# A change to a kernel

A Trainium2 kernel in Tile for eight cores. Each change is traced through the code before it is run; then its result is given, and at the end why.

## The inputs

From the reference program:

~~~python
D_MODEL = 1024
BATCH = 1
SEQ = 128
DEPTH = 1
DEC_BATCH = 1
DEC_SEQ = 2048
PAST_LEN = 256
GRID_W = 64
MIX_WIDTH = D_MODEL
POOL_WINDOWS = (2, 4, 8, 16)
POOL_WIDTH = MIX_WIDTH // 4
POOL_GROUP = POOL_WIDTH // len(POOL_WINDOWS)
ATTN_WIDTH = MIX_WIDTH - POOL_WIDTH
N_HEADS = 6
HEAD_DIM = ATTN_WIDTH // (2 * N_HEADS)
V_DIM = 2 * HEAD_DIM
IN_WIDTH = POOL_WIDTH + 3 * ATTN_WIDTH
N_EXPERTS = 16
CAPACITY_FACTOR = 2
D_EXPERT = D_MODEL
ROPE_BASE = 10000.0
EPS = 1e-6
Q_BLOCK = 128
kernel_name = "hybrid_pool_diffattn_ec_moe_diffusion_step"
_drawn_inputs = setup_float32
def setup_float32(seed: int = 0) -> dict:
    key = jax.random.key(0)
    ks = jax.random.split(key, 32)
    f32 = jnp.float32
    nrm = lambda k, shape, s: jax.random.normal(k, shape, f32) * s
    D = D_MODEL
    return {
        "x_prompt": nrm(ks[0], (BATCH, SEQ, D), 1.0),
        "x_sample": nrm(ks[1], (DEC_BATCH, DEC_SEQ, D), 1.0),
        "cache_k": nrm(ks[2], (DEC_BATCH, DEPTH, PAST_LEN, N_HEADS, 2, HEAD_DIM), 1.0),
        "cache_v": nrm(ks[3], (DEC_BATCH, DEPTH, PAST_LEN, N_HEADS, V_DIM), 1.0),
        "c": nrm(ks[4], (DEC_BATCH, D), 1.0),
        "c_ctx": nrm(ks[5], (D,), 1.0),
        "norm1_g": 1.0 + nrm(ks[6], (DEPTH, D), 0.02),
        "norm2_g": 1.0 + nrm(ks[7], (DEPTH, D), 0.02),
        "w_ada": nrm(ks[8], (DEPTH, D, 6 * D), 0.5 * D ** -0.5),
        "b_ada": nrm(ks[9], (DEPTH, 6 * D), 0.02),
        "w_in": nrm(ks[10], (DEPTH, D, IN_WIDTH), D ** -0.5),
        "q_norm_g": 1.0 + nrm(ks[11], (DEPTH, HEAD_DIM), 0.02),
        "k_norm_g": 1.0 + nrm(ks[12], (DEPTH, HEAD_DIM), 0.02),
        "lambda_q1": nrm(ks[13], (DEPTH, HEAD_DIM), 0.1),
        "lambda_k1": nrm(ks[14], (DEPTH, HEAD_DIM), 0.1),
        "lambda_q2": nrm(ks[15], (DEPTH, HEAD_DIM), 0.1),
        "lambda_k2": nrm(ks[16], (DEPTH, HEAD_DIM), 0.1),
        "subln_g": 1.0 + nrm(ks[17], (DEPTH, V_DIM), 0.02),
        "w_pool": nrm(ks[18], (DEPTH, len(POOL_WINDOWS), POOL_GROUP, POOL_GROUP), POOL_GROUP ** -0.5),
        "pool_scale": 1.0 + nrm(ks[19], (DEPTH, POOL_WIDTH), 0.1),
        "w_out": nrm(ks[20], (DEPTH, MIX_WIDTH, D), MIX_WIDTH ** -0.5),
        "w_router": nrm(ks[21], (DEPTH, D, N_EXPERTS), D ** -0.5),
        "w_gate": nrm(ks[22], (DEPTH, N_EXPERTS, D, D_EXPERT), D ** -0.5),
        "w_up": nrm(ks[23], (DEPTH, N_EXPERTS, D, D_EXPERT), D ** -0.5),
        "w_down": nrm(ks[24], (DEPTH, N_EXPERTS, D_EXPERT, D), D_EXPERT ** -0.5),
    }
def setup_float32(seed=0):
    import zlib
    import numpy as np
    out = dict(_drawn_inputs(seed))
    spreads = {}
    factors = {'cache_k': 6.348,
     'cache_v': 5.296,
     'norm1_g': 2.875,
     'norm2_g': 8.0,
     'q_norm_g': 8.0,
     'k_norm_g': 3.16,
     'lambda_q1': 8.0,
     'lambda_k1': 8.0,
     'lambda_q2': 8.0,
     'lambda_k2': 8.0,
     'subln_g': 8.0,
     'pool_scale': 4.328}
    for name, (base, spread) in spreads.items():
        noise = np.random.default_rng([zlib.crc32(name.encode()), seed]).standard_normal(out[name].shape)
        drawn = base * np.exp(spread * noise) if base else spread * noise
        out[name] = __import__('jax').numpy.asarray(drawn.astype(out[name].dtype))
    for name, factor in factors.items():
        out[name] = (out[name] * factor).astype(out[name].dtype)
    return out
def setup_inputs():
    return {k: jnp.asarray(v).astype(jnp.bfloat16) for k, v in setup_float32(0).items()}
~~~

## The kernel

This version passes the check below. Parts that the changes do not touch are left out, as marked.

~~~python
import math
import numpy as np
import concourse.bass as bass
from concourse import mybir
from concourse.libnrt import ArmIdentity, get_dma_mask_from_physical
from concourse.kernels.custom_comms.mesh import (
    tile_mesh_allgather_device,
    tile_mesh_reducescatter_device,
)
BF = mybir.dt.bfloat16
F16 = mybir.dt.float16
F32 = mybir.dt.float32
I32 = mybir.dt.int32
U32 = mybir.dt.uint32
AF = mybir.ActivationFunctionType
OP = mybir.AluOpType
AX = mybir.AxisListType
ALL8 = [list(range(8))]
CORE = ("core_a", "core_b", "hbm")
EPS = 1e-6
NT = 272
LAM0 = 0.8 - 0.6
def input_shard_spec():
    return {
        "w_ada": (None, None, CORE),
        "b_ada": (None, CORE),
        "w_gate": (None, CORE, None, None),
        "w_up": (None, CORE, None, None),
        "w_down": (None, CORE, None, None),
    }
def _consts():
# ... lines 32 to 63 left out
    def pool_mat(T, w):
        left = w // 2
        right = w - 1 - left
        tt = np.arange(T)
        lo = np.maximum(tt - left, 0)
        hi = np.minimum(tt + right, T - 1) + 1
        m = np.zeros((T, T), np.float32)
        for i in range(T):
            m[i, lo[i] : hi[i]] = 1.0 / (hi[i] - lo[i])
            m[i, i] -= 1.0
        return m
# ... lines 75 to 105 left out
    c["tri"] = (p[:, None] < p[None, :]).astype(np.float16)
    c["iota"] = np.broadcast_to(np.arange(256, dtype=np.float16)[None], (128, 256)).copy()
    tv = np.zeros((128, 17, 3), np.float32)
    for cc in range(16):
# ... lines 110 to 120 left out
def kernel(tc, ins, outs):
    nc = tc.nc
    pid = nc.partition_id()
    V, S, P, G, Y = nc.vector, nc.scalar, nc.tensor, nc.gpsimd, nc.sync
    CN = {k: nc.inline_tensor(v, name="cst_" + k) for k, v in _consts().items()}
    modall = nc.dram_tensor("modall", [8, 2, 768], F32)
    h2all = nc.dram_tensor("h2all", [8 * NT, 1024], BF)
    affall = nc.dram_tensor("affall", [8, 16, NT], F32)
    yds = [nc.dram_tensor("yds%d" % h, [2048, 256], BF) for h in range(4)]
    ydp = [nc.dram_tensor("ydp%d" % h, [128, 256], BF) for h in range(4)]
    def bcast(ap1d, n, parts=128):
        return ap1d.rearrange("(o n) -> o n", o=1).broadcast_to([parts, n])
    S.preload_act_table_set("natural_log_exp_and_others")
    base = tc.alloc_tile_pool(name="base", bufs=1, side="left")
    def cload(name, shape, dt, pool=base, eng=None):
        t = pool.tile(shape, dt, name="t_" + name)
        (eng or Y).dma_start(out=t[:], in_=CN[name][:])
        return t
    kv = tc.alloc_tile_pool(name="kv", bufs=1, side="right")
    ph1 = tc.alloc_tile_pool(name="ph1", bufs=1, side="right")
    wk1 = tc.alloc_tile_pool(name="wk1", bufs=2, side="right")
    px_ = tc.alloc_tile_pool(name="pmix", bufs=1, side="left")
    xkp = tc.alloc_tile_pool(name="xkp", bufs=1, side="left")
    mo1 = tc.alloc_tile_pool(name="modp", bufs=1, side="left")
    cc2 = mo1.tile([128, 2, 8], BF, name="cc2")
    Y.dma_start(out=cc2[:, 0, :], in_=ins["c"][0, :].rearrange("(p j) -> p j", j=8))
    Y.dma_start(out=cc2[:, 1, :], in_=ins["c_ctx"][:].rearrange("(p j) -> p j", j=8))
    wada = mo1.tile([128, 8, 768], BF, name="wada")
# ... lines 149 to 151 left out
    bada = mo1.tile([2, 768], BF, name="bada")
    S.dma_start(out=bada[:], in_=bcast(ins["b_ada"][0, :], 768, 2))
    xt = base.tile([128, 3, 1024], BF, name="xt")
    xs_in = ins["x_sample"][0]
    xp_in = ins["x_prompt"][0]
    cmat = base.tile([128, 3, 128], F16, name="cmat")
    S.dma_start(out=cmat[:], in_=CN["cmat"][:])
    S.dma_start(out=xt[:, 0:2, :], in_=xs_in[bass.ds(pid * 256, 256), :].rearrange("(c p) d -> p c d", p=128))
    S.dma_start(out=xt[0:16, 2, :], in_=xp_in[bass.ds(pid * 16, 16), :])
# ... lines 161 to 168 left out
    rowt = ph1.tile([24, 128], BF, name="rowt")
    G.memset(rowt[:], 0.0)
    S.dma_start(out=rowt[0:8, :], in_=ins["norm1_g"][0, :].rearrange("(j p) -> j p", p=128))
    for k, nme in ((8, "q_norm_g"), (9, "k_norm_g")):
        S.dma_start(out=rowt[k : k + 1, :].rearrange("o (h d) -> o h d", h=2), in_=ins[nme][0:1, :].rearrange("o (h d) -> o h d", h=1).broadcast_to([1, 2, 64]))
    S.dma_start(out=rowt[10:11, :], in_=ins["subln_g"][0:1, :])
    S.dma_start(out=rowt[16:24, :], in_=ins["norm2_g"][0, :].rearrange("(j p) -> j p", p=128))
    S.dma_start(out=rowt[11:13, :], in_=ins["pool_scale"][0, :].rearrange("(j p) -> j p", p=128))
    win = ph1.tile([128, 8, 2560], BF, name="win")
# ... lines 178 to 180 left out
    rope = ph1.tile([128, 2, NT], F32, name="rope")
# ... lines 182 to 185 left out
    KT = kv.tile([128, 8, 12, NT], F16, name="KT")
    KC = kv.tile([128, 12, 256], F16, name="KC")
    VS = kv.tile([128, 8, 2, 6, 130], F16, name="VS")
    VC = kv.tile([128, 2, 6, 130], F16, name="VC")
    VP = kv.tile([128, 6, 130], F16, name="VP")
    QA = kv.tile([128, 12 * NT + 16], F16, name="QA")
    QA3 = QA[:, 0 : 12 * NT].rearrange("p (i t) -> p i t", t=NT)
    mixT = base.tile([128, 8, NT], F16, name="mixT")
    eps = base.tile([128, 1], F32, name="eps")
    V.memset(eps[:], EPS)
    ps = tc.alloc_tile_pool(name="ps1", bufs=2, space=bass.MemoryType.PSUM)
    modr = ph1.tile([16, 768], F32, name="modr")
    with tc.high_priority():
        sc = mo1.tile([128, 2, 8], F16, name="sc")
        se = mo1.tile([128, 2, 8], F32, name="se")
# ... lines 201 to 204 left out
        mrow = mo1.tile([2, 768], F32, name="mrow")
        pm0 = ps.tile([128, 512], F32, name="z", bufs=4)
        pm1 = ps.tile([128, 512], F32, name="ssq")
# ... lines 208 to 214 left out
    ph2 = tc.alloc_tile_pool(name="ph2", bufs=1, side="left")
    ss = base.tile([128, 4], F32, name="ss")
    rstd = base.tile([128, 4], F32, name="rstd")
    NR = (128, 128, 48)
    diags = []
    G.memset(ss[:], 1.0)
    for ch in range(3):
        n = NR[ch]
        jk = wk1.tile([128, 1024], BF, name="jk", bufs=1)
# ... lines 224 to 226 left out
    for ch in range(3):
        n = NR[ch]
        dg = ph1.tile([128, 128], F16, name="dg%d" % ch)
        V.tensor_scalar(dg[:n], ident[:n], rstd[:n, ch : ch + 1], None, OP.mult)
        diags.append(dg)
    xnT = xkp.tile([128, 8, 304], F32, name="xk", tag="xk")
    for j in range(8):
        px = ps.tile([128, 512], F32, name="rot")
# ... lines 235 to 237 left out
        if j % 2:
            S.copy(xnT[:, j, :], px[:, 0:304])
        else:
            V.tensor_copy(xnT[:, j, :], px[:, 0:304])
    prow = ps.tile([128, 1024], BF, name="ssq")
    identb = ph1.tile([128, 128], BF, name="identb")
    G.tensor_copy(identb[:], ident)
    P.transpose(prow[:, 0:24], rowt[:], identb[0:24, 0:24])
    cols = base.tile([128, 24], F32, name="cols")
# ... lines 247 to 251 left out
    pmc = ps.tile([128, 512], F32, name="ssq")
    for i in range(6):
        P.transpose(pmc[:, i * 16 : i * 16 + 16], modr[:, i * 128 : i * 128 + 128], ident32[0:16, 0:16])
    modc = ph1.tile([128, 2, 8, 6], F32, name="modc")
    modf = modc[:].rearrange("p s r i -> p s (r i)")
    s1 = ph1.tile([128, 2, 8], F32, name="s1")
    hT = ph1.tile([128, 8, 304], F16, name="hT")
    with tc.high_priority():
# ... lines 260 to 262 left out
        for j in range(8):
            if j % 2 == 0:
                S.activation(hT[:, j, 0:256], xnT[:, j, 0:256], AF.Identity, scale=s1[:, 0, j : j + 1], bias=modf[:, 0, j : j + 1])
            else:
                V.tensor_scalar(hT[:, j, 0:256], xnT[:, j, 0:256], s1[:, 0, j : j + 1], modf[:, 0, j : j + 1], OP.mult, OP.add)
        for E, a, b, s in ((G, 256, 288, 1), (V, 288, 304, 0)):
# ... lines 269 to 272 left out
    m2c = base.tile([128, 2, 8], F32, name="m2c")
    sh2c = base.tile([128, 2, 8], F32, name="sh2c")
# ... lines 275 to 277 left out
    cosg = ph1.tile([128, 2, NT], F32, name="cosg")
    sinq = ph1.tile([128, NT], F32, name="sinq")
    rotg = ph1.tile([128, 2, 128], F16, name="rotg")
# ... lines 281 to 285 left out
    bands = px_.tile([128, 4, 2, 256], F16, name="bands")
    bandc = px_.tile([48, 4, NT], F16, name="bandc")
    wpb = px_.tile([128, 2, 128], BF, name="wpb")
    pt = px_.tile([128, 3, 256], F16, name="pt")
    ck = ph2.tile([128, 2, 768], BF, name="ck")
    cv = ph2.tile([128, 2, 768], BF, name="cv")
    lamv = ph2.tile([1, 4, 64], BF, name="lamv")
# ... lines 293 to 295 left out
    for r in range(4, 8):
        kz = V.memset(KT[64:128, r : r + 1].rearrange("p r i t -> p (r i t)").bitcast(F32), 0.0)
        tc.add_manual_dep(
# ... lines 299 to 315 left out
    kob = xkp.tile([128, 8, 304], F32, name="kob", tag="xk")
    kown = kob[0:64].rearrange("p a b -> p (a b)").bitcast(F16)[:, 0 : 12 * NT].rearrange("p (i t) -> p i t", t=NT)
    vown = ph2.tile([128, 2, 6, 130], F16, name="vown")
    vpo = ph2.tile([16, 6, 130], F16, name="vpo")
# ... lines 320 to 322 left out
    def cache_k():
        for c in range(2):
            for q in range(2):
                pk = ps.tile([128, 1024], BF, name="z", bufs=4)
                for i in range(6):
                    P.transpose(pk[0:64, i * 128 : i * 128 + 128], ck[:, c, (6 * q + i) * 64 : (6 * q + i) * 64 + 64], identb[:])
                (S.copy if q else V.tensor_copy)(KC[0:64, 6 * q : 6 * q + 6, c * 128 : c * 128 + 128], pk[0:64, 0:768].rearrange("p (i t) -> p i t", i=6))
    st = {}
    def qk_a(m):
        z = ps.tile([128, 512], F32, name="z", bufs=4)
        for j in range(8):
            P.matmul(z[:, 0:NT], win[:, j, 256 + m * 128 : 384 + m * 128], hT[:, j, 0:NT], start=(j == 0), stop=(j == 7))
        sq = wk1.tile([128, NT], F16, name="sq")
        S.activation(sq[:], z[:, 0:NT], AF.Square, scale=1.0 / 16)
        st[m] = (z, sq)
    def qk_b(m):
        z, sq = st[m]
        w = 1 if m >= 6 else 0
        pm = ps.tile([128, 512], F32, name="ssq")
        P.matmul(pm[:, 0:NT], blk4, sq[:], start=True, stop=True)
        rs = wk1.tile([128, NT], F32, name="rs")
        S.activation(rs[:], pm[:, 0:NT], AF.Ln, bias=eps[:])
        S.activation(rs[:], rs[:], AF.Exp, scale=-0.5)
        zn = wk1.tile([128, NT], F16, name="zn")
        V.tensor_tensor(zn[:], z[:, 0:NT], rs[:], OP.mult)
        t1 = wk1.tile([128, NT], F16, name="t1")
        G.tensor_tensor(t1[:], zn[:], cosg[:, w], OP.mult)
        st[m] = (zn, t1)
    def qk_c(m):
        zn, t1 = st.pop(m)
        isk = m >= 6
        h = m % 6
        pr = ps.tile([128, 512], F32, name="rot")
        P.matmul(pr[:, 0:NT], rotg[:, 1 if isk else 0], zn[:], start=True, stop=True)
        t2 = wk1.tile([128, NT], F16, name="t2")
        V.tensor_tensor(t2[:], pr[:, 0:NT], rope[:, 1] if isk else sinq[:], OP.mult)
        dst = kown if isk else QA3
        for n in range(2):
            V.tensor_tensor(dst[0:64, 2 * h + n, :], t1[64 * n : 64 * n + 64], t2[64 * n : 64 * n + 64], OP.add)
    def qk_chunks(ms, after={}):
        k = len(ms)
        for x in range(k + 2):
            if x < k:
                qk_a(ms[x])
            if 1 <= x <= k:
                qk_b(ms[x - 1])
            if x >= 2:
                qk_c(ms[x - 2])
                after.get(ms[x - 2], lambda: None)()
    def v_part(ch):
        n = NR[ch]
        a = ch * 128
        pv = ps.tile([128, 512], F32, name="z", bufs=4)
        for j in range(8):
            P.matmul(pv[:n], hT[:, j, a : a + n], win[:, j, 1792:2304], start=(j == 0), stop=(j == 7))
        pw = ps.tile([128, 512], F32, name="z", bufs=4)
        for j in range(8):
            P.matmul(pw[:n, 0:256], hT[:, j, a : a + n], win[:, j, 2304:2560], start=(j == 0), stop=(j == 7))
        dv = vown[:, ch] if ch < 2 else vpo[:]
        n = 128 if ch < 2 else 16
        S.copy(dv[:, 0:4, 0:128], pv[0:n].rearrange("p (h d) -> p h d", d=128))
        S.copy(dv[:, 4:6, 0:128], pw[0:n, 0:256].rearrange("p (h d) -> p h d", d=128))
    def p_part(ch):
        n = NR[ch]
        a = ch * 128
        pp = ps2.tile([128, 512], F32, name="s2")
        for j in range(8):
            P.matmul(pp[:n, 0:256], hT[:, j, a : a + n], win[:, j, 0:256], start=(j == 0), stop=(j == 7))
        S.copy(pt[:n, ch, :], pp[:n, 0:256])
    VSf = VS[:].rearrange("p r c h d -> p r (c h d)")
    VPf = VP[:].rearrange("p h d -> p (h d)")
    def pass1(h):
        late = None
        for qc in range(2):
            mx = px_.tile([128, 2, 5], F32, name="mx", bufs=3)
            for b in range(5):
                w = 512 if b < 4 else 256
                for n in range(2):
                    i = 2 * h + n
                    s1p = ps2.tile([128, 512], F32, name="s1")
                    rhs = KT[:, 2 * b : 2 * b + 2, i, 0:256] if b < 4 else KC[:, i, :]
                    P.matmul(s1p[:, 0:w], QA3[:, i, qc * 128 : qc * 128 + 128], rhs, start=True, stop=True)
                    V.reduce_max(mx[:, n, b : b + 1], s1p[:, 0:w], AX.X)
# ... lines 406 to 408 left out
            nm = px_.tile([128, 2], F16, name="nm", bufs=3)
            V.tensor_reduce(nm[:], mx[:], AX.X, OP.max, negate=True)
            def late(qc=qc, nm=nm):
                mp = ps2.tile([128, 512], F32, name="s1")
                for n in range(2):
                    P.matmul(mp[64:65, n * 128 : n * 128 + 128], nm[:, n : n + 1], ident, start=True, stop=True, skip_group_check=True)
                V.tensor_copy(QA3[64:65, 2 * h : 2 * h + 2, qc * 128 : qc * 128 + 128], mp[64:65, 0:256].rearrange("p (n q) -> p n q", n=2))
# ... lines 416 to 419 left out
    with tc.collective(replica_groups=ALL8, shared_outs=[KT[0:64], VSf, VPf], sems=4) as cc:
        ik = []
        def send_k(g):
            hs = slice(6 * g, 6 * g + 6)
            ik.append(cc.remote_dma_broadcast_einops(KT[0:64, :, hs], kown[:, hs], remote_sem=cc.sems[g], repeat="R p h t -> S p R h t"))
        iv = []
        def send_v():
            v_part(1)
            iv.append(cc.remote_dma_broadcast_einops(VSf, vown[:].rearrange("p c h d -> p (c h d)"), remote_sem=cc.sems[2], repeat="R p f -> S p R f"))
# ... lines 429 to 432 left out
        ps1 = tc.alloc_tile_pool(name="psA", bufs=1, space=bass.MemoryType.PSUM)
        ps2 = tc.alloc_tile_pool(name="psB", bufs=3, space=bass.MemoryType.PSUM)
        i2 = cc.remote_dma_broadcast_einops(VPf, vpo[:].rearrange("p h d -> p (h d)"), remote_sem=cc.sems[3], repeat="R p f -> S (R p) f")
        for g in range(2):
            cc.wait_inc(cc.sems[g], ik[g], acquire=[KT[0:64, :, 6 * g : 6 * g + 6]])
        p1 = pass1(0)
        for ch in range(3):
# ... lines 440 to 444 left out
        lt = ph2.tile([1, 2, 64], F32, name="lt")
        G.tensor_tensor(lt[:, 0], lamv[:, 0], lamv[:, 1], OP.mult)
        G.tensor_tensor(lt[:, 1], lamv[:, 2], lamv[:, 3], OP.mult)
        le = ph2.tile([1, 2], F32, name="le")
        V.tensor_reduce(le[:], lt[:], AX.X, OP.add)
        S.activation(le[:], le[:], AF.Exp)
        nl1 = ph2.tile([1, 1], F32, name="nl1")
        V.tensor_tensor(nl1[:], le[:, 1:2], le[:, 0:1], OP.subtract)
        V.tensor_scalar(nl1[:], nl1[:], -LAM0, None, OP.add)
        onesr = base.tile([1, 128], F32, name="onesr")
        G.memset(onesr[:], 1.0)
        pnl = ps2.tile([128, 512], F32, name="s2")
        P.matmul(pnl[:, 0:1], onesr[:], nl1[:], start=True, stop=True)
        nlam = base.tile([128, 1], F32, name="nlam")
        V.tensor_copy(nlam[:], pnl[:, 0:1])
        cc.wait_inc(cc.sems[2], iv[0], acquire=[VSf])
        cc.wait_inc(cc.sems[3], i2, acquire=[VPf])
    wk1.release()
    ph1.release()
# ... lines 464 to 476 left out
    identb2 = base.tile([128, 128], BF, name="identb2")
    G.tensor_copy(identb2[:], ident)
    mid = tc.alloc_tile_pool(name="mid", bufs=1, side="left")
    mbs = mid.tile([128, 4, 1024], F32, name="mbs")
    cb = mid.tile([128, 2, 16], F32, name="cb")
    wr2 = mid.tile([128, 2, 8, 16], F32, name="wr2")
    aff = mid.tile([128, 3, 16], F32, name="aff")
    affT = mid.tile([16, NT], F32, name="affT")
    w0 = tc.alloc_tile_pool(name="w0", bufs=1, side="left")
    W = {}
    wsrc = {"g": "w_gate", "u": "w_up", "d": "w_down"}
    def load_w(nm, pool, after=None):
        t = pool.tile([128, 8, 1024], BF, name="w" + nm)
        src = ins[wsrc[nm[0]]][0, int(nm[1])].rearrange("(j p) n -> p j n", p=128)
        for q in range(2):
            d = Y.dma_start(out=t[:, 4 * q : 4 * q + 4], in_=src[:, 4 * q : 4 * q + 4])
            if after is not None:
                sync_after(d, after)
        W[nm] = t
    def sync_after(d, after):
        tc.add_manual_dep(
            d.ins, after.ins.name,
            mybir.DependencyInfo(mybir.DependencyClass.Sync, mybir.DependencyReason.DATA),
            reason="keeps the DMA queues free for the exchange",
        )
    load_w("g0", w0)
    wo = tc.alloc_tile_pool(name="wo", bufs=1, side="left")
    wout = wo.tile([128, 8, 1024], BF, name="wout")
    g2b = wo.tile([128, 1024], BF, name="g2b")
    wrb = wo.tile([128, 8, 16], BF, name="wrb")
    pat = tc.alloc_tile_pool(name="pat", bufs=1, side="left")
    at = tc.alloc_tile_pool(name="att", bufs=3, side="left")
    def extra():
        for gp in range(2):
            pb = ps2.tile([128, 512], F32, name="s1")
# ... lines 512 to 517 left out
            pl = pat.tile([128, NT], F16, name="pl")
            V.tensor_copy(pl[:], pb[:, 0:NT])
            yield
            pq = ps2.tile([128, 512], F32, name="s1")
# ... lines 522 to 524 left out
        kp = pat.tile([64, 12, 128], F16, name="kp")
        G.tensor_copy(kp[:].rearrange("p i (r t) -> p i r t", r=8), KT[0:64, :, :, 256:272].rearrange("p r i t -> p i r t"))
        cko = pat.tile([128, 12, 64], BF, name="cko")
        yield
        for q in range(2):
            pk = ps2.tile([128, 1024], F16, name="s1")
# ... lines 531 to 535 left out
        cvo = pat.tile([128, 6, 128], BF, name="cvo")
        G.tensor_copy(cvo[:], VP[:, :, 0:128])
        Y.dma_start(out=outs[3][0, 0], in_=cvo[:])
        psc4 = ps2.tile([128, 512], F32, name="s1")
# ... lines 540 to 543 left out
        pmx = pat.tile([128, 3], F32, name="pmx")
        V.tensor_reduce(pmx[:], sc3, AX.X, OP.max, negate=True)
        yield
        pe = pat.tile([128, 3, 128], F32, name="pe")
        psm = pat.tile([128, 3], F32, name="psm")
# ... lines 549 to 552 left out
        lsel = pat.tile([128, 1], F32, name="lsel")
        V.scalar_tensor_tensor(lsel[:], nlam[:], pmk[:, 0:1], pmk[:, 1:2], OP.mult, OP.add)
        V.tensor_scalar(psm[:], psm[:], lsel[:], None, OP.mult)
        pa = pat.tile([128, 3, 128], F16, name="pa")
# ... lines 557 to 560 left out
        ppt = ps2.tile([128, 1024], F16, name="s1")
        for b in range(3):
            P.transpose(ppt[:, b * 128 : b * 128 + 128], pa[:, b], ident)
        paT = pat.tile([128, 3, 128], F16, name="paT")
# ... lines 565 to 567 left out
        pov = ps2.tile([128, 512], F32, name="s1")
# ... lines 569 to 573 left out
        pon = pat.tile([128, 2, 128], F16, name="pon")
        pov_s = pat.tile([128, 2, 128], F32, name="pov_s")
        pos_ = pat.tile([128, 2], F32, name="pos_")
        poj = pat.tile([128, 128], F32, name="poj")
# ... lines 578 to 586 left out
        pot = ps2.tile([128, 1024], F16, name="s1")
# ... lines 588 to 591 left out
    O = {}
    pts = {}
    def scores(g):
        h, kc = g // 18, g % 18
        s2 = ps2.tile([128, 512], F32, name="s2")
        for n in range(2):
            i = 2 * h + n
            hf = (kc % 2) * 128
            lh = KT[:, kc // 2, i, hf : hf + 128] if kc < 16 else KC[:, i, hf : hf + 128]
            P.matmul(s2[:, n * 256 : n * 256 + 256], lh, QA3[:, i, 0:256], start=True, stop=True)
        pt2 = at.tile([128, 512], F16, name="pt2")
        S.activation(pt2[:], s2[:], AF.Exp)
        pts[g] = pt2
    def values(g):
        h, kc = g // 18, g % 18
        if kc == 0:
            O[h] = [ps1.tile([128, 512], F32, name="o%d" % n) for n in range(2)]
        pt2 = pts.pop(g)
        vv = VS[:, kc // 2, kc % 2, h, 0:129] if kc < 16 else VC[:, kc % 2, h, 0:129]
        for n in range(2):
            for qc in range(2):
                P.matmul(O[h][n][:, qc * 129 : qc * 129 + 129], pt2[:, n * 256 + qc * 128 : n * 256 + qc * 128 + 128], vv, start=(kc == 0 and qc == 0), stop=(kc == 17), skip_group_check=True)
    def finish(h):
        Oh = O.pop(h)
        osb = at.tile([128, 2, 258], F32, name="osb", bufs=2)
        S.copy(osb[:, 0], Oh[0][:, 0:258])
        V.tensor_copy(osb[:, 1], Oh[1][:, 0:258])
        rc = at.tile([128, 2, 2], F32, name="rc")
        V.reciprocal(rc[:], osb[:].rearrange("p n (q d) -> p n q d", d=129)[:, :, :, 128])
        V.tensor_scalar(rc[:, 1, :], rc[:, 1, :], nlam[:], None, OP.mult)
        oc = at.tile([128, 2, 128], F32, name="oc")
        os_ = at.tile([128, 2], F32, name="os")
        oj = at.tile([128, 128], F32, name="oj")
# ... lines 625 to 630 left out
        on = at.tile([128, 2, 128], F16, name="on")
# ... lines 632 to 634 left out
    def finish_t(h, on):
        tp = ps2.tile([128, 1024], F16, name="s2")
        for qc in range(2):
            P.transpose(tp[:, qc * 128 : qc * 128 + 128], on[:, qc], ident)
        V.tensor_scalar(mixT[:, 2 + h, 0:256], tp[:, 0:256], slg, 1.0 - LAM0, OP.mult, OP.mult)
# ... lines 640 to 643 left out
    def load_mod(t, s, pn):
        f = t[:].rearrange("p a b -> p (a b)")
        Y.dma_start(out=f[:, 0:256], in_=bcast(modall[2, s, 512:768], 256, pn))
        Y.dma_start(
            out=f[:, 256:4096].rearrange("p (r f) -> p r f", r=5),
            in_=modall[3:8, s, :].rearrange("(o r) f -> o r f", o=1).broadcast_to([pn, 5, 768]),
        )
    load_mod(mbs, 0, 128)
    def between(h):
        if h == 1:
            zt = mid.tile([128, 512], BF, name="zt")
# ... lines 655 to 662 left out
        if h == 1:
# ... lines 664 to 666 left out
            wrf = at.tile([128, 8, 16], F32, name="wrf", bufs=1)
            G.tensor_copy(wrf[:], wrb[:])
            crow = at.tile([1, 2, 16], F32, name="crow", bufs=1)
            for s in range(2):
                pc = ps2.tile([128, 512], F32, name="s1")
# ... lines 672 to 674 left out
            pc = ps2.tile([128, 512], F32, name="s1")
            P.matmul(pc[:, 0:32], onesr[:], crow[:].rearrange("p s e -> p (s e)"), start=True, stop=True)
            V.tensor_copy(cb[:].rearrange("p s e -> p (s e)"), pc[:, 0:32])
    NEXT = (1, 1, 1, 1, 1, 2, 1, 2, 1, 2, 1, 2, 1, 2, 1, 1, 1, 1)
    nxt = iter(())
    done = None
    for g in range(110):
        if g < 108:
            if g % 18 == 0:
                for _ in nxt:
                    pass
                nxt = pass1(g // 18 + 1) if g < 90 else iter(())
            scores(g)
            for _ in range(NEXT[g % 18]):
# ... lines 689 to 700 left out
    for ch in range(2):
        for hf in range(2):
            po[ch, hf] = ps2.tile([128, 512], F32, name="s2" if (ch, hf) == (1, 1) else "s1")
    def proj(j):
        for ch in range(2):
            for hf in range(2):
                P.matmul(po[ch, hf][:], mixT[:, j, ch * 128 : ch * 128 + 128], wout[:, j, hf * 512 : hf * 512 + 512], start=(j == 0), stop=(j == 7))
# ... lines 708 to 715 left out
    x1p = tc.alloc_tile_pool(name="x1p", bufs=1, side="right")
    mbg = x1p.tile([16, 1024], F32, name="mbg")
    Y.dma_start(out=mbg[:, 0:256], in_=bcast(modall[6, 1, 512:768], 256, 16))
    Y.dma_start(out=mbg[:, 256:1024], in_=bcast(modall[7, 1, :], 768, 16))
    w1 = tc.alloc_tile_pool(name="w1", bufs=1, side="right")
    op = tc.alloc_tile_pool(name="outp", bufs=2, side="left")
    mbp = op.tile([16, 3, 1024], F32, name="mbp", bufs=1)
# ... lines 723 to 736 left out
    def oa(ch):
        n = NR2[ch]
        a = ch * 128
        mb = mbs if ch < 2 else mbp
        if ch == 2:
            for hf in range(2):
                po[2, hf] = ps.tile([128, 512], F32, name="po2")
                for j in range(8):
                    P.matmul(po[2, hf][:n], mixT[:, j, a : a + n], wout[:, j, hf * 512 : hf * 512 + 512], start=(j == 0), stop=(j == 7))
        x1 = op.tile([128, 1024], F32, name="x1", bufs=3)
        for hf in range(2):
            cs = slice(hf * 512, hf * 512 + 512)
            V.tensor_tensor(x1[:n, cs], po[ch, hf][:n], mb[:n, 0, cs], OP.mult)
            (G if hf else V).tensor_tensor(x1[:n, cs], x1[:n, cs], xt[:n, ch, cs], OP.add)
        s2s = op.tile([128, 1], F32, name="s2s", bufs=3)
        h2b = x1p.tile([128, 1024], BF, name="h2b", bufs=3)
# ... lines 753 to 756 left out
    def ob(ch):
        n = NR2[ch]
        a = ch * 128
        sp = 0 if ch < 2 else 1
        x1, s2s, h2b = X1[ch]
        x1T = op.tile([128, 8, 128], F32, name="x1T")
        for q in range(2):
            tp = ps.tile([128, 4, 128], F32, name="tp", bufs=1 + 1)
# ... lines 765 to 767 left out
            if q:
                S.copy(x1T[:, 4 * q : 4 * q + 4, 0:n], tp[:, :, 0:n])
            else:
                V.tensor_copy(x1T[:, 4 * q : 4 * q + 4, 0:n], tp[:, :, 0:n])
        lg = ps.tile([128, 512], F32, name="lg")
        for j in range(8):
            P.matmul(lg[:n, 0:16], x1T[:, j, 0:n], wr2[:, sp, j, :], start=(j == 0), stop=(j == 7))
        l2 = op.tile([128, 16], F32, name="l2")
        V.scalar_tensor_tensor(l2[:n], lg[:n, 0:16], s2s[:n], cb[:n, sp, :], OP.mult, OP.add)
        nm2 = op.tile([128, 1], F32, name="nm2")
        V.tensor_reduce(nm2[:n], l2[:n], AX.X, OP.max, negate=True)
        sm2 = op.tile([128, 1], F32, name="sm2")
# ... lines 780 to 782 left out
        tq = ps.tile([128, 512], F32, name="lg")
        P.transpose(tq[0:16, 0:n], aff[:n, ch, :], ident32[:n, :n])
        V.tensor_copy(affT[:, a : a + n], tq[0:16, 0:n])
    def oc_(ch):
        n = NR2[ch]
        a = ch * 128
        x1, s2s, h2b = X1[ch]
        mb = mbs if ch < 2 else mbp
        tm = op.tile([128, 1024], F32, name="tm", bufs=1)
        for hf in range(2):
            cs = slice(hf * 512, hf * 512 + 512)
            V.scalar_tensor_tensor(tm[:n, cs], x1[:n, cs], s2s[:n], mb[:n, 2, cs], OP.mult, OP.mult)
            (V if hf else G).tensor_tensor(h2b[:n, cs], tm[:n, cs], mb[:n, 1, cs], OP.add)
        return h2b
    def od(ch):
        n = NR2[ch]
        a = ch * 128
        x1, s2s, h2b = X1[ch]
        x1b = op.tile([128, 1024], BF, name="x1b")
        S.copy(x1b[:n], x1[:n])
        for q in range(4):
            yo = yds[q][bass.ds(pid * 256 + a, n), :] if ch < 2 else ydp[q][bass.ds(pid * 16, 16), :]
            S.dma_start(out=yo, in_=x1b[:n, q * 256 : q * 256 + 256])
    with tc.collective(replica_groups=ALL8, shared_outs=[h2v[0], affall[:]], sems=2) as cc:
        oa(0)
        oa(1)
        ps2.release()
        ps1.release()
        ps = tc.alloc_tile_pool(name="ps3", bufs=2, space=bass.MemoryType.PSUM)
        ob(0)
        i0 = cc.remote_dma_broadcast_einops(h2v[0], oc_(0)[:], remote_sem=cc.sems[0], repeat="R p d -> S (R p) d")
        oa(2)
        ob(1)
        ob(2)
        i4 = cc.remote_dma_broadcast_einops(affall[:], affT[:], remote_sem=cc.sems[1], repeat="R e t -> S R e t")
        hb1 = oc_(1)
        hb2 = oc_(2)
        for ch in range(3):
            od(ch)
        cc.wait_inc(cc.sems[1], i4, acquire=[affall[:]])
        cc.wait_inc(cc.sems[0], i0, acquire=[h2v[0]])
    op.release()
    wo.release()
    sl = tc.alloc_tile_pool(name="sel", bufs=1, side="left")
    bc = sl.tile([128, 8, 256], F32, name="bc")
    bp = sl.tile([2, 8, 16], F32, name="bp")
    for e in range(2):
        row = affall[:, bass.ds(pid * 2 + e, 1), :]
        bcd = (Y if e else S).dma_start(out=bc[64 * e : 64 * e + 64], in_=row[:, :, 0:256].rearrange("r o t -> o r t").broadcast_to([64, 8, 256]))
    bpd = Y.dma_start(out=bp[:], in_=affall[:, bass.ds(pid * 2, 2), 256:272].rearrange("r e t -> e r t"))
    with tc.collective(replica_groups=ALL8, shared_outs=[h2v[1], h2v[2]], sems=2) as cc:
        i1 = cc.remote_dma_broadcast_einops(h2v[1], hb1[:], remote_sem=cc.sems[0], repeat="R p d -> S (R p) d")
        sync_after(cc.last_trigger, bpd)
        i2 = cc.remote_dma_broadcast_einops(h2v[2], hb2[:16], remote_sem=cc.sems[1], repeat="R p d -> S (R p) d")
        cc.wait_inc(cc.sems[0], i1, acquire=[h2v[1]])
        cc.wait_inc(cc.sems[1], i2, acquire=[h2v[2]])
    ps.release()
    ps = tc.alloc_tile_pool(name="ps4", bufs=1, space=bass.MemoryType.PSUM)
    cand, sel2, sel2f, tri, iot, tok = scst
    blk1 = scst2
    ones = sl.tile([128, 128], F16, name="ones")
    V.memset(ones[:], 1.0)
    thr = sl.tile([128, 1], I32, name="thr")
    bas = sl.tile([128, 1], I32, name="bas")
    V.memset(bas[:], 0)
    msk = sl.tile([128, 2048], F16, name="msk")
    SPL = 1088
    cnt = sl.tile([128, 1], F32, name="cnt")
    gef = sl.tile([128, 1], F16, name="gef")
    stp = sl.tile([128, 1], I32, name="stp")
    bcf = bc[:].rearrange("p r t -> p (r t)")
    pg = ps.tile([128, 512], F32, name="pgate")
    cn2 = sl.tile([128, 1], F32, name="cn2")
    nxt = sl.tile([128, 1], I32, name="nxt")
    V.tensor_tensor(thr[:], bas[:], cand[:, 0:1], OP.bitwise_or)
    for it, sft in enumerate((24, 18, 12, 6, 0)):
        V.tensor_scalar(msk[:, 0:SPL], bcf[:, 0:SPL], thr[:].bitcast(F32), None, OP.is_ge)
        S.activation(msk[:, 0:SPL], msk[:, 0:SPL], AF.Identity, accum_out=cn2[:])
        V.tensor_scalar(msk[:, SPL:], bcf[:, SPL:], thr[:].bitcast(F32), 0.0, OP.is_ge, OP.add, accum_out=cnt[:])
        if it < 4:
            V.tensor_tensor(nxt[:], bas[:], cand[:, it + 1 : it + 2], OP.bitwise_or)
        gi = V.tensor_scalar(gef[:], cnt[:], cn2[:], 255.5, OP.add, OP.is_ge)
        pn = ps.tile([128, 512], F32, name="pn")
        P.matmul(pn[:, 0:1], blk1[:], gef[:], start=True, stop=True)
        V.tensor_scalar(stp[:], pn[:, 0:1], -1.0, float(1 << sft), OP.add, OP.mult)
        if it < 4:
            V.tensor_tensor(thr[:], nxt[:], stp[:], OP.bitwise_or)
        V.tensor_tensor(bas[:], bas[:], stp[:], OP.bitwise_or)
        for c in range(4 * it, min(4 * it + 4, 17)):
            if c < 16:
                mm = P.matmul(pg[:, 2 * c : 2 * c + 2], bcf[:, c * 128 : c * 128 + 128], sel2f[:], start=True, stop=True)
            else:
                mm = P.matmul(pg[:, 32:34], bp[:].rearrange("p r t -> p (r t)"), ident32[0:2, 0:2], start=True, stop=True)
            sync_after(mm, gi)
    atk = sl.tile([128, 2, 17], F32, name="atk")
    S.copy(atk[:].rearrange("p e c -> p c e"), pg[:, 0:34].rearrange("p (c e) -> p c e", e=2))
    V.tensor_scalar(msk[:], bcf, bas[:].bitcast(F32), None, OP.is_ge)
    bpf = bp[:].rearrange("p r t -> p (r t)")
    m8 = sl.tile([2, 16], F32, name="m8")
    rep = sl.tile([2, 128], F32, name="rep")
    V.max(m8[:, 0:8], bpf)
    V.match_replace(rep[:], m8[:, 0:8], bpf, -1.0)
    V.max(m8[:, 8:16], rep[:])
    mkp = sl.tile([2, 128], F16, name="mkp")
    V.tensor_scalar(mkp[:], bpf, m8[:, 15:16], None, OP.is_ge)
    pm = ps.tile([128, 512], F32, name="pm")
    for c in range(16):
        P.matmul(pm[:, 2 * c : 2 * c + 2], msk[:, c * 128 : c * 128 + 128], sel2[:], start=True, stop=True)
    P.matmul(pm[:, 32:34], mkp[:], ident[0:2, 0:2], start=True, stop=True)
    mt = sl.tile([128, 2, 17], F16, name="mt")
    V.tensor_copy(mt[:].rearrange("p e c -> p c e"), pm[:, 0:34].rearrange("p (c e) -> p c e", e=2))
    mtf = mt[:].rearrange("p e c -> p (e c)")
    pp1 = ps.tile([128, 512], F32, name="pp1")
    P.matmul(pp1[:, 0:34], tri[:], mtf, start=True, stop=True)
    pp2 = ps.tile([128, 512], F32, name="pp2")
    P.matmul(pp2[:, 0:34], ones[:], mtf, start=True, stop=True)
    tot = sl.tile([128, 2, 17], F32, name="tot")
    V.tensor_copy(tot[:].rearrange("p e c -> p (e c)"), pp2[:, 0:34])
    cum = sl.tile([128, 2, 17], F32, name="cum")
    on1 = sl.tile([128, 17], F32, name="on1")
    V.memset(on1[:], 1.0)
    V.memset(cum[:], 0.0)
    for e in range(2):
        V.tensor_tensor_scan(cum[:, e, 0:16], on1[:, 0:16], tot[:, e, 0:16], 0.0, OP.mult, OP.add)
    V.tensor_tensor(cum[:, :, 0:16], cum[:, :, 0:16], tot[:, :, 0:16], OP.subtract)
    pos = sl.tile([128, 2, 17], F32, name="pos")
    posf = pos[:].rearrange("p e c -> p (e c)")
    V.scalar_tensor_tensor(posf, pp1[:, 0:34], 1.0, cum[:].rearrange("p e c -> p (e c)"), OP.add, OP.add)
    V.tensor_tensor(posf, posf, mtf, OP.mult)
    V.tensor_scalar(posf, posf, -1.0, None, OP.add)
    vals = sl.tile([128, 2, 17, 5], BF, name="vals")
    glo = sl.tile([128, 2, 17], F32, name="glo")
    for e in range(2):
        G.tensor_copy(vals[:, e, :, 0:3], tok[:].rearrange("p (c k) -> p c k", k=3))
    G.tensor_copy(vals[:, :, :, 3], atk[:])
    G.tensor_tensor(glo[:], atk[:], vals[:, :, :, 3], OP.subtract)
    G.tensor_copy(vals[:, :, :, 4], glo[:])
    gidx = sl.tile([128, 6], I32, name="gidx")
    yidx = sl.tile([128, 6], I32, name="yidx")
    gat = sl.tile([128, 6], F32, name="gat")
    gtm = sl.tile([128, 6, 5], F32, name="gtm")
    G.memset(gtm[:], 0.0)
    CK = [((3 * e, 128, 0), (3 * e + 1, 128, 128), (3 * e + 2, 16, 256)) for e in range(2)]
    xgs = {}
    for e in range(2):
        pr = ps.tile([128, 512], F32, name="pr%d" % e)
        for c in range(17):
            ns = 256 if c < 16 else 16
            o1 = sl.tile([128, 256], F16, name="o1", bufs=3)
            V.tensor_scalar(o1[:, 0:ns], iot[:, 0:ns], pos[:, e, c : c + 1], None, OP.is_equal)
            if c < 16:
                for hf in range(2):
                    P.matmul(pr[:, 5 * hf : 5 * hf + 5], o1[:, hf * 128 : hf * 128 + 128], vals[:, e, c, :], start=(c == 0 and hf == 0), stop=(c == 15), skip_group_check=True)
            else:
                P.matmul(pr[0:16, 10:15], o1[:, 0:16], vals[:, e, c, :], start=False, stop=True, skip_group_check=True)
        k = slice(3 * e, 3 * e + 3)
        V.tensor_copy(gtm[:, 3 * e : 3 * e + 2, :], pr[:, 0:10].rearrange("p (k f) -> p k f", f=5))
        V.tensor_copy(gtm[0:16, 3 * e + 2, :], pr[0:16, 10:15])
        V.scalar_tensor_tensor(gidx[:, k], gtm[:, k, 1], 16.0, gtm[:, k, 0], OP.mult, OP.add)
        V.scalar_tensor_tensor(yidx[:, k], gtm[:, k, 2], 16.0, gtm[:, k, 0], OP.mult, OP.add)
        V.tensor_tensor(gat[:, k], gtm[:, k, 3], gtm[:, k, 4], OP.add)
        for kk, n, a in CK[e]:
            xg = sl.tile([128, 1024], BF, name="xg", bufs=5)
            xgs[kk] = xg
            gd = G.indirect_dma_start(
                out=xg[:n], out_offset=None, in_=h2all[:, :],
                in_offset=bass.IndirectOffsetOnAxis(ap=gidx[:n, kk : kk + 1].bitcast(U32), axis=0),
            )
    ps.release()
    for nm in ("g1", "u1", "d1"):
        load_w(nm, w1, after=gd)
    ex = tc.alloc_tile_pool(name="ex", bufs=2, side="left")
    psx = tc.alloc_tile_pool(name="ps5", bufs=2, space=bass.MemoryType.PSUM)
    hids = []
    xeTs = []
    def turn(e):
        xeT = ex.tile([128, 8, NT], BF, name="xeT")
        xeTs.append(xeT)
        for k, n, a in CK[e]:
            xg = xgs[k]
            for q in range(2):
                tp = psx.tile([128, 4, 256], BF, name="tp")
                for kk in range(4):
                    j = 4 * q + kk
                    P.transpose(tp[:, kk, 0:n], xg[:n, j * 128 : j * 128 + 128], identb2[:n, :n])
                V.tensor_copy(xeT[:, 4 * q : 4 * q + 4, a : a + n], tp[:, :, 0:n])
    def hidden(e):
        xeT = xeTs[e]
        hid = ex.tile([128, 8, NT], BF, name="hid")
        hids.append(hid)
        for f in range(8):
            pg = psx.tile([128, 512], F32, name="pg")
            pu = psx.tile([128, 512], F32, name="pu")
            for wt, t in ((W["g%d" % e], pg), (W["u%d" % e], pu)):
                for j in range(8):
                    P.matmul(t[:, 0:NT], wt[:, j, f * 128 : f * 128 + 128], xeT[:, j, :], start=(j == 0), stop=(j == 7))
            sg = ex.tile([128, NT], F32, name="sg")
            S.activation(sg[:], pg[:, 0:NT], AF.Silu)
            V.tensor_tensor(hid[:, f, :], sg[:], pu[:, 0:NT], OP.mult)
    last = {}
    def down(e, q0, nq):
        w = 256 * nq
        cs = slice(q0 * 256, q0 * 256 + w)
        for k, n, a in CK[e][::-1]:
            yb = ex.tile([128, 512], BF, name="yb", bufs=3)
            gb = mbs[:, 3] if n == 128 else mbg[:]
            py = psx.tile([128, 512], F32, name="py")
            for f in range(8):
                P.matmul(py[:n, 0:w], hids[e][:, f, a : a + n], W["d%d" % e][:, f, cs], start=(f == 0), stop=(f == 7))
            V.scalar_tensor_tensor(yb[:n, 0:w], py[:n, 0:w], gat[:n, k : k + 1], gb[:n, cs], OP.mult, OP.mult)
            for q in range(q0, q0 + nq):
                sd = G.indirect_dma_start(
                    out=(yds if n == 128 else ydp)[q][:, :], out_offset=bass.IndirectOffsetOnAxis(ap=yidx[:n, k : k + 1].bitcast(U32), axis=0),
                    in_=yb[:n, (q - q0) * 256 : (q - q0) * 256 + 256], in_offset=None, compute_op=OP.add,
                )
                last[q, k] = sd
                if n == 128:
                    if k % 3 == 0:
                        tc.declare_no_dep(sd.ins, last[q, k + 1].ins, reason="an expert's slots name distinct rows")
                    if e == 1:
                        for k0 in (0, 1):
                            sync_after(sd, last[q, k0])
    turn(0)
    hidden(0)
    turn(1)
    down(0, 0, 2)
    down(0, 2, 2)
    hidden(1)
    def halves(t, n):
        f = t[:].rearrange("p a b -> p (a b)")
        return [f[:, i * 4096 : i * 4096 + 4096].rearrange("p (r f) -> p r f", r=8) for i in range(n)]
    rcv = halves(w0.tile([128, 8, 1024], BF, name="wg0"), 2) + halves(w1.tile([128, 8, 1024], BF, name="wu0"), 2)
    rcp = ex.tile([128, 1024], BF, name="rcp", bufs=1)
    fall = halves(w1.tile([128, 8, 1024], BF, name="wg1"), 2) + halves(w1.tile([128, 8, 1024], BF, name="wu1"), 2)
    falp = ex.tile([128, 1024], BF, name="falp", bufs=1)
    fo = ex.tile([128, 4, 512], BF, name="fo", bufs=1)
    fp = ex.tile([16, 1024], BF, name="fp", bufs=1)
    incs = {}
    def cq(q, n=1):
        return slice(q * 256, q * 256 + 256 * n)
    def a2a(cc, q, sem):
        i0 = cc.remote_dma_broadcast_einops(rcv[q], yds[q][:].rearrange("(q two) d -> q (two d)", two=2), remote_sem=sem, rearrange="R (S p) f -> S p R f")
        for k0 in (3, 4):
            sync_after(cc.last_trigger, last[q, k0])
        i1 = cc.remote_dma_broadcast_einops(rcp[:, cq(q)], ydp[q][:], remote_sem=sem, rearrange="R (S p) f -> S (R p) f")
        incs[q] = i0 + i1
    def fold(q):
        pa_ = psx.tile([128, 512], F32, name="pu" if q % 2 else "pg")
        for R in range(8):
            P.matmul(pa_[:], identb2[:], rcv[q][:, R, :], start=(R == 0), stop=(R == 7))
        V.tensor_copy(fo[:, q, 0:256], pa_[:, 0:256])
        S.copy(fo[:, q, 256:512], pa_[:, 256:512])
        pc_ = psx.tile([128, 512], F32, name="py")
        P.matmul(pc_[0:16, 0:256], fsel[:], rcp[:, cq(q)], start=True, stop=True)
        V.tensor_copy(fp[:, cq(q)], pc_[0:16, 0:256])
    ident_of = [ArmIdentity(k, n=512) for k in range(512)]
    def send0(cc, q, sem):
        for arm in tc.SwitchCoreId([mybir.EngineType.Pool], n=512):
            r = arm.logical % 8
            chip = int(arm) - int(arm) % 8
            peers = [ident_of[chip + k] for k in range(8)]
            root = [k for k in peers if k.logical % 8 == 0][0]
            masks = [get_dma_mask_from_physical(int(k) % 128, int(root) % 128) for k in peers]
            m = masks[int(arm) % 8]
            kw = dict(remote_sem=sem, pid=root.pa.pnc, routing_id=root.pa.rid, dma_engine_mask=m)
            cc.remote_dma(fall[q][:, r, :], fo[:, q, :], **kw)
            if q == 3:
                cc.remote_dma(falp[16 * r : 16 * r + 16, :], fp[:], **kw)
            if r == 0:
                cc.wait_inc(sem, (1 + (q == 3)) * sum(bin(x).count("1") for x in masks), acquire=[fall[q]] + ([falp[:]] if q == 3 else []))
    def store(q):
        with tc.If(pid == 0):
            for two in range(2):
                Y.dma_start(
                    out=outs[1][0].rearrange("(r p two) d -> two p r d", r=8, two=2)[two][:, :, cq(q)],
                    in_=fall[q][:, :, two * 256 : two * 256 + 256],
                )
            if q == 3:
                Y.dma_start(out=outs[0][0], in_=falp[:])
    with tc.collective(replica_groups=ALL8, shared_outs=rcv + [rcp[:], falp[:]] + fall, sems=8) as cc:
        def fold_send(q):
            cc.wait_inc(cc.sems[q], incs[q], acquire=[rcv[q], rcp[:, cq(q)]])
            fold(q)
            send0(cc, q, cc.sems[4 + q])
            store(q)
        for q in range(4):
            down(1, q, 1)
            if q:
                a2a(cc, q - 1, cc.sems[q - 1])
        fold_send(0)
        a2a(cc, 3, cc.sems[3])
        for q in range(1, 4):
            fold_send(q)
    psx.release()
    ex.release()
    sl.release()
    w0.release()
    mid.release()
    px_.release()
    base.release()
    w1.release()
    x1p.release()
~~~

## The check

Each version is built for the chip and then run in the instruction-level simulator with its race detector on. The run must end, and the outputs must be finite and agree with the reference within bounds. A version can fail by a data race, a semaphore race, a deadlock, NaN or inf, wrong values, a read of memory that it has not written, or a refusal by the build. The simulator fills memory that was never written with NaN and refuses most reads of bytes that still belong to an earlier tile. Tile gives a tile its slot at its first write; tiles of one tag take their slots in the order in which the code first writes them, while other ready work may be reordered; a deadlock over slots is found when the kernel is built. The race detector takes semaphore waits and drains, with what follows from them, as order. Queue order serves between TensorE's matmuls and transposes, except in the row-tile case below; on another engine it does not order a compute instruction's write after an earlier compute instruction's read, whatever the distance. It also counts as data races, when nothing orders them, two engines on one PSUM bank and 32-partition quadrant, reads included; two matmuls from different row tiles of one tiling mode into one bank and quadrant; and two Pool instructions in which different Q7 cores both read or both write the same 16 partitions, the cores being counted from each operand's start partition. A wait on an engine's compute instruction covers its earlier compute instructions. Most reads of SBUF or PSUM bytes last written under another tensor's name are refused, padding included.

## Change 1, to the kernel above

~~~diff
--- before.py
+++ after.py
@@ -1005,8 +1005,6 @@
     turn(0)
     hidden(0)
     turn(1)
-    down(0, 0, 2)
-    down(0, 2, 2)
     hidden(1)
     def halves(t, n):
         f = t[:].rearrange("p a b -> p (a b)")
@@ -1015,8 +1013,6 @@
     rcp = ex.tile([128, 1024], BF, name="rcp", bufs=1)
     fall = halves(w1.tile([128, 8, 1024], BF, name="wg1"), 2) + halves(w1.tile([128, 8, 1024], BF, name="wu1"), 2)
     falp = ex.tile([128, 1024], BF, name="falp", bufs=1)
-    fo = ex.tile([128, 4, 512], BF, name="fo", bufs=1)
-    fp = ex.tile([16, 1024], BF, name="fp", bufs=1)
     incs = {}
     def cq(q, n=1):
         return slice(q * 256, q * 256 + 256 * n)
@@ -1030,11 +1026,11 @@
         pa_ = psx.tile([128, 512], F32, name="pu" if q % 2 else "pg")
         for R in range(8):
             P.matmul(pa_[:], identb2[:], rcv[q][:, R, :], start=(R == 0), stop=(R == 7))
-        V.tensor_copy(fo[:, q, 0:256], pa_[:, 0:256])
-        S.copy(fo[:, q, 256:512], pa_[:, 256:512])
+        V.tensor_copy(fall[q][:, 0, 0:256], pa_[:, 0:256])
+        S.copy(fall[q][:, 0, 256:512], pa_[:, 256:512])
         pc_ = psx.tile([128, 512], F32, name="py")
         P.matmul(pc_[0:16, 0:256], fsel[:], rcp[:, cq(q)], start=True, stop=True)
-        V.tensor_copy(fp[:, cq(q)], pc_[0:16, 0:256])
+        V.tensor_copy(falp[0:16, cq(q)], pc_[0:16, 0:256])
     ident_of = [ArmIdentity(k, n=512) for k in range(512)]
     def send0(cc, q, sem):
         for arm in tc.SwitchCoreId([mybir.EngineType.Pool], n=512):
@@ -1045,11 +1041,12 @@
             masks = [get_dma_mask_from_physical(int(k) % 128, int(root) % 128) for k in peers]
             m = masks[int(arm) % 8]
             kw = dict(remote_sem=sem, pid=root.pa.pnc, routing_id=root.pa.rid, dma_engine_mask=m)
-            cc.remote_dma(fall[q][:, r, :], fo[:, q, :], **kw)
-            if q == 3:
-                cc.remote_dma(falp[16 * r : 16 * r + 16, :], fp[:], **kw)
-            if r == 0:
-                cc.wait_inc(sem, (1 + (q == 3)) * sum(bin(x).count("1") for x in masks), acquire=[fall[q]] + ([falp[:]] if q == 3 else []))
+            if r:
+                cc.remote_dma(fall[q][:, r, :], fall[q][:, 0, :], **kw)
+                if q == 3:
+                    cc.remote_dma(falp[16 * r : 16 * r + 16, :], falp[0:16, :], **kw)
+            else:
+                cc.wait_inc(sem, (1 + (q == 3)) * sum(bin(x).count("1") for k, x in zip(peers, masks) if k.logical % 8), acquire=[fall[q]] + ([falp[:]] if q == 3 else []))
     def store(q):
         with tc.If(pid == 0):
             for two in range(2):
@@ -1066,10 +1063,12 @@
             send0(cc, q, cc.sems[4 + q])
             store(q)
         for q in range(4):
-            down(1, q, 1)
+            if q == 3:
+                fold_send(0)
+            down(0, q, 1)
             if q:
                 a2a(cc, q - 1, cc.sems[q - 1])
-        fold_send(0)
+            down(1, q, 1)
         a2a(cc, 3, cc.sems[3])
         for q in range(1, 4):
             fold_send(q)
~~~

### Trace

1. The hunks, in order.
 - Hunk 1 drops `down(0, 0, 2)` and `down(0, 2, 2)` before `hidden(1)`. This touches `hids[0]`, `W["d0"]`, tags `yb` and `py`, and `yds`, `ydp`, `last`.
 - Hunk 2 drops the tiles `fo` (4096 bytes a partition) and `fp` (2048 bytes).
 - Hunk 3 makes `fold` write `fall[q][:, 0, ...]` and `falp[0:16, cq(q)]`.
 - Hunk 4: in `send0`, cores with `r` nonzero send from `fall[q][:, 0, :]` and `falp[0:16, :]`. The root sends nothing, and its wait count leaves out the root's mask.
 - Hunk 5: the loop becomes `down(0, q, 1)`, `a2a(q-1)`, `down(1, q, 1)`, with `fold_send(0)` at the head of trip 3.

2. Moved `down(0)`: are its inputs still alive? `hid` comes from `ex` with `bufs=2`, and there are exactly two `hid` tiles, so `hids[0]` and `hids[1]` coexist. `W["d0"]` is tile `wd0`. The later tiles take the names `wg0`, `wu0`, `wg1`, `wu1`, none of them `wd0`, so no tag reuses it. `gat`, `yidx`, `mbs` and `mbg` are released only after the collective. The pages `rcv` takes over were read by `hidden(0)`, and those `fall` takes over by `hidden(1)`; both stand before the collective.

3. Does the `last` dictionary hold each key when read? Trip 0: `down(0,0,1)` visits k=2, 1, 0. At k=0 it reads `last[0,1]`, just set. `down(1,0,1)` visits k=5, 4, 3. At k=4 and 3, `sync_after(sd, last[q, k0])` reads `last[0,0]` and `last[0,1]`, both set. At k=3 `declare_no_dep` reads `last[0,4]`, set. Trips 1 to 3 repeat with their own q. No key is missing.

4. Could `a2a` send a half-summed quarter? Trip 1: `down(0,1,1)`, then `a2a(cc, 0, cc.sems[0])`, whose trigger is tied to `last[0,3]` and `last[0,4]`, set in trip 0. Each of those was tied to `last[0,0]` and `last[0,1]`, so all four accumulates into `yds[0]` have landed. Trip 2 sends quarter 1, trip 3 quarter 2, and after the loop quarter 3. The scatters of trip q go to `yds[q]`, another DRAM tensor than `yds[q-1]`.
 The prompt rows of k=2 and k=5 go to `ydp[q]` with no declared exemption, so tracked dependences order them, and the send of `ydp[q]` after them. The exemption for two slots of one expert rests on distinct rows. The Trainium skill's DMA page says indices within one accumulating DMA must be unique and that accumulates on the same bytes must be ordered by a completion semaphore; between the experts the `sync_after` lines supply that.

5. `fold_send(0)` in trip 3: does it wait for something not yet issued? `cc.wait_inc(cc.sems[0], incs[0], ...)` needs every core's `a2a(0)`, written in trip 1 on every core, and its scatters in trip 0. `incs[0]` is a Python value set in trip 1. Then `send0(0)` has the root wait on `sems[4]`. Its seven peers reach their send after their own `sems[0]` wait, which depends on nothing from the root beyond trip 1. The root's `a2a(2)` stands after this wait, but no peer needs it before sending quarter 0. There is no cycle. For `fold_send(1)` to `(3)` all exchanges are already in program order ahead.

6. PSUM tags in the new order. `ps5` holds `tp`, `pg`, `pu`, `py`, each one bank with `bufs=2`: eight banks. `fold(0)` takes `pg` and `py` between `down(1,2,1)` and `down(0,3,1)`. The earlier `py` tiles are freed by the `yb` operations ahead, which wait for nothing that comes later. `fold` itself has the Vector and Scalar engines read two halves of `pa_` in one bank; tracking by bank serialises those reads, and only the destinations changed.

7. `fall[q][:, 0]` as a destination: can it hit bytes still used as weights? `fall` lies in new tiles named `wg1` and `wu1`, last read by `hidden(1)`. The copies read `pa_`, produced by matmuls traced after `hidden(1)` on the same `rcv` data. Besides Tile's slot release, TensorE matmuls complete in program order by the Trainium skill's TensorE page, so a wait on the fold's matmul covers the old weight reads.

8. Local write against remote writes on the root. Peers r=1..7 write `fall[q][:, r, :]`, elements 512r to 512r+511 of the 4096-element half, for example 512..1023 and 3584..4095. The root's copies fill 0..255 and 256..511. They are disjoint. For `falp`, peers write rows 16r to 16r+15, 16..127; the local copy fills rows 0..15. On the other cores nobody writes `fall` or `falp` remotely, because every `remote_dma` names the root. The source is read after the two copies, on a tracked read of the same tile.

9. Is every byte of a send written? `fall[q][:, 0, :]` is 512 elements, filled by two halves. `falp[0:16, :]` goes out only at q=3; folds 0, 1, 2, 3 have then filled columns 0..255, 256..511, 512..767 and 768..1023. No source is rewritten after its send: each q has its own `fall[q]`, and `falp` is sent last. Operands begin at partition 0; the engines write bf16 to SBUF, which is legal, and the DMA goes SBUF to SBUF.

10. Count at the root. Senders are the seven `r` nonzero arms, each using `masks[int(arm) % 8]`. The wait sums bits over `zip(peers, masks)` where `k.logical % 8` is nonzero: the same seven masks, since `masks` is built in order of `peers`. For q=3 each peer sends twice, and the factor `1 + (q == 3)` is 2. With 16-bit masks, purely as an illustration, that is 112 and 224. Each q uses its own `sems[4+q]`, so no other increment can meet the wait.

11. The root's own block in `store`: is it ordered after its copies, now that the root arm sends nothing? The arm holds `wait_inc(..., acquire=[fall[q]] ...)`, which claims all of `fall[q]` after the Vector and Scalar writes to row block 0; `store` reads `fall[q]` after it. The store touches those copied bytes by tracked name as well. The same holds for `falp[:]`. Root is `logical % 8 == 0` and the store condition is `pid == 0`, the pairing the data layout already uses.

12. Values. `fall[q][:, 0]` on the root is the block the root formerly sent to itself, and `falp[0:16]` likewise, so `store` sees r=0..7 complete. The sums in `yds` keep expert 0 before expert 1.

13. One question stays open: `fall` and `falp` are `shared_outs` and are now written and read locally before `acquire`. No printed line shows the collective forbidding this, and the bytes are disjoint from all arrivals. Space shrinks by 6144 bytes a partition in `ex`.

14. Weighing: keys, counts, slots and order all close. The riskiest new access is the local copy into `fall[q][:, 0, ...]` inside the collective, closed by `cc.remote_dma(fall[q][:, r, :], ...)` under `if r:`, which never reaches block 0. A pass is forecast, with a residual doubt about builder rules for `shared_outs`.

Verdict before the run: it passes the check (chance of passing: 77 in 100).

### Result

The version passed the check.

## Why change 1 passed

A near version deadlocked:

~~~text
concourse.bass_interp.DeadlockException: Deadlock detected!
 Core 0 deadlocked waiting for Sem106 (collective_5_88), sem=96 is_ge 104 in instruction I-18041
 Core 0 deadlocked waiting for Sem96 (barrier_Pool_Activation_PE_DVE_SP_gather), sem=3 is_ge 4 in instruction I-15009
~~~

From that version to this one:

~~~diff
--- before.py
+++ after.py
@@ -1047,5 +1047,5 @@
                     cc.remote_dma(falp[16 * r : 16 * r + 16, :], falp[0:16, :], **kw)
             else:
-                cc.wait_inc(sem, (1 + (q == 3)) * sum(bin(x).count("1") for x in masks[1:]), acquire=[fall[q]] + ([falp[:]] if q == 3 else []))
+                cc.wait_inc(sem, (1 + (q == 3)) * sum(bin(x).count("1") for k, x in zip(peers, masks) if k.logical % 8), acquire=[fall[q]] + ([falp[:]] if q == 3 else []))
     def store(q):
         with tc.If(pid == 0):
~~~

The easiest place to break is the root's count in `send0`. After the change the root sends nothing to itself; its block is copied in place by `V.tensor_copy(fall[q][:, 0, 0:256], ...)` and `S.copy`. So the announced total must leave out exactly the root's own mask.

The root is the peer with `k.logical % 8 == 0`, while `peers` runs over `ident_of[chip + k]`. `zip(peers, masks) if k.logical % 8` drops the root by its logical number, matching `if r:` on the sending side.

The near version used `masks[1:]`, which drops list position 0. Core 0 stopped at `sem=96 is_ge 104`, which is 8 short. A wait after the join takes the largest total over the arms, and the join pads the other arms up to it, but the shortfall here is that of the root's own arm. The two sums differ only if the root is not at position 0 and the two masks differ in bit count. The dropped mask has 8 bits fewer than the root's, or 4 if this is the `q == 3` semaphore, where the factor is 2; the message does not say which. The Pool barrier stuck at 3 of 4 is likely a consequence.

The deciding rule, that announced counts are really waited for by later accesses of the acquired buffers and at the kernel's end, is a settled fact of the tools.

The local copies stand before `wait_inc`, so they do not wait for it, and peers write only blocks 1 to 7.

The trace in hindsight. The forecast was right. Step 10 decided it: same seven senders, same seven masks, factor 2 at q=3. Its 112 and 224 were marked as an illustration; the near run's shortfall of 8 shows that the masks differ in bit count, so the real masks are not all 16 bits.

Step 5 is false in "has the root wait on `sems[4]`" and "stands after this wait": by default `cc.wait_inc` executes nothing and holds no engine. Later accesses of `fall[0]`, here `store(0)`, wait, and `a2a(2)` is not one of them, so `a2a(2)` is not held by it. The absence of a cycle still follows.

The open doubt of step 13, local writes into `shared_outs` before the acquire, is settled for the checker by the pass; no run on a chip is shown. Step 11's pairing of `pid == 0` with the root rested on an assumption.

To carry over. When a sender drops its transfer to itself, check that the receiver's announced count leaves out that same sender's mask by identity, not by list position, since the masks can differ in bit count and the root need not come first.
